# A change to a kernel

A Trainium2 kernel in raw Bass. Each change is traced through the code before it is run; then its result is given, and at the end why.

## The inputs

From the reference program:

~~~python
D_MODEL = 2048
BATCH = 1
SEQ = 256
DEPTH = 1
HEAD_DIM = 64
N_MIXERS = 4
GROUP_WIDTH = D_MODEL // N_MIXERS
N_HEADS = GROUP_WIDTH // HEAD_DIM
NSA_KV_HEADS = 2
NSA_GQA = N_HEADS // NSA_KV_HEADS
CMP_LEN = 32
CMP_STRIDE = 16
SLC_LEN = 64
SLC_TOP = 16
WINDOW = 512
FORCE_BONUS = 1.0e3
N_BUCKETS = 32
MAX_DISTANCE = 1024
CONV_W = 3
CHUNK = 128
Q_BLOCK = 128
D_FF = -(-8 * D_MODEL // (3 * 256)) * 256
NEG_INF = -1.0e30
A_Q_COLS = N_HEADS * HEAD_DIM
A_KV_COLS = 6 * NSA_KV_HEADS * HEAD_DIM
A_GATE_COLS = 3 * N_HEADS
B_COLS = 3 * GROUP_WIDTH
C_COLS = 2 * GROUP_WIDTH
D_COLS = 3 * GROUP_WIDTH
SPLIT_POINTS = (A_Q_COLS, A_Q_COLS + A_KV_COLS, A_Q_COLS + A_KV_COLS + A_GATE_COLS, A_Q_COLS + A_KV_COLS + A_GATE_COLS + B_COLS, A_Q_COLS + A_KV_COLS + A_GATE_COLS + B_COLS + C_COLS)
W_IN_COLS = SPLIT_POINTS[-1] + D_COLS
DEPTH_2 = 2
GRID_W = 64
N_MIXERS_2 = 2
BLOCK_Q = 128
ROPE_THETA = 10000.0
RMS_EPS = 1e-6
LN_EPS = 1e-5
A_HEADS = 16
A_KV_HEADS = 4
def setup_inputs(seed=0):
    out = dict(first_inputs(seed))
    for name, value in second_inputs(seed + 1).items():
        if name != "x":
            out[name + "_2"] = value
    return out
def setup_inputs(seed=0):
    import zlib
    import numpy as np
    out = dict(_drawn_inputs(seed))
    spreads = {}
    factors = {'q_gain': 4.786, 'k_gain': 4.59, 'attn_q_gain_2': 23.227, 'attn_k_gain_2': 25.2}
    for name, (base, spread) in spreads.items():
        noise = np.random.default_rng([zlib.crc32(name.encode()), seed]).standard_normal(out[name].shape)
        drawn = base * np.exp(spread * noise) if base else spread * noise
        out[name] = __import__('jax').numpy.asarray(drawn.astype(out[name].dtype))
    for name, factor in factors.items():
        out[name] = (out[name] * factor).astype(out[name].dtype)
    return out
~~~

## The kernel

This version passes the check below. Parts that the changes do not touch are left out, as marked.

~~~python
import math
from contextlib import ExitStack
import numpy as np
import concourse.bass as bass
from concourse import mybir
F32 = mybir.dt.float32
F32R = mybir.dt.float32r
ALU = mybir.AluOpType
ACT = mybir.ActivationFunctionType
AX = mybir.AxisListType.X
P = 128
T = 256
# ... lines 13 to 17 left out
CK = 4
# ... lines 19 to 22 left out
NH = 8
NG = 2
GW = D // 4
NCMP = 15
# ... lines 27 to 49 left out
def two_blocks(nc, A, out):
# ... lines 51 to 60 left out
    raw = at("raw", 0, [P, RAWS, CK, W])
# ... lines 62 to 67 left out
    ident, ntri, nones, triu = (cst[:, n, :] for n in range(4))
# ... lines 69 to 73 left out
    sqT = at("sqT", R0 + 16 * KB, [P, 2, CK, T])
    sqs = at("sqs", R0 + 24 * KB, [P, CK, T])
# ... lines 76 to 89 left out
    bias = at("bias", MS + 8 * KB, [P, NH, T + 32])
# ... lines 91 to 97 left out
    qZ = at("qZ", PJ + 12 * KB, [P, NH, T])
    TQ = at("TQ", R0, [P, J, W])
# ... lines 100 to 106 left out
    PcT = at("PcT", R0 + 22 * KB, [P, 2 * NH, P])
# ... lines 108 to 184 left out
    bank = [b[:, :] for b in psd]
# ... lines 186 to 193 left out
    pcm = at("pcm", R0 + 30 * KB, [P, 2 * NH, 16])
# ... lines 195 to 206 left out
    act_c, dve_c, pool_c = sem("act_chain"), sem("dve_chain"), sem("pool_chain")
    ret_c, reta_c = sem("ret_chain"), sem("reta_chain")
    x_in = [sem(f"x_in{n}") for n in range(FB + 1)]
    w_first, x_act, x_dve, ssx_ps = sem("w_first"), sem("x_act"), sem("x_dve"), sem("ssx_ps")
# ... lines 211 to 217 left out
    cs_full, cs_sub, cs_exp, pc_ready, pc_T, pcT_out = (
        sem(x) for x in ("cs_full", "cs_sub", "cs_exp", "pc_ready", "pc_T", "pcT_out"))
# ... lines 220 to 247 left out
        def link(self, ins):
            ins.then_inc(self.s, 1)
            self.n += 1
            self.eng.wait_ge(self.s, self.base + self.n)
    def half_no(ph, c, hf, i):
        before, per = PLAN[ph][:2]
# ... lines 254 to 265 left out
        before, per, _, _, _ = PLAN[ph]
# ... lines 267 to 371 left out
    X_AT = {0: [("kt", n) for n in range(4)], 2: [("kt", n) for n in range(4, 8)], 5: [("sq", 0)],
            6: [("kt", n) for n in range(8, 12)], 7: [("sq", 1)], 8: [("sq", 2)], 9: [("kt", n) for n in range(12, 16)],
            11: [("sq", 3)]}
    X_DONE = {step: n + 1 for n, step in enumerate(step for p in sorted(X_AT) for step in X_AT[p])}
# ... lines 376 to 383 left out
    NU = 2 * NH
# ... lines 385 to 396 left out
    OUT2 = [(0, 0), (0, 1), (0, 2), (1, 0), (1, 1), (1, 2), (0, 3), (1, 3)] + [(b, cc) for b in (2, 3) for cc in range(4)]
# ... lines 398 to 402 left out
    def _(sp):
# ... lines 404 to 412 left out
        for c in range(1, 4 * NB1):
            b, cc = where1(c)
            col, n, _ = BLOCKS1[b]
            if c in (2, 4, 5):
                n_ = {2: 1, 4: 2, 5: 3}[c]
                ks = slice(CK * n_, CK * n_ + CK)
                sp.dma_start(xT[:, ks, :], A["x_t"][:, ks, :]).then_inc(x_in[n_ + 1], 16)
            load(sp, "in1", c, [(0, n, chunk(A["w_in"][0], cc, col, n))])
# ... lines 421 to 428 left out
        for b, (kind, g) in enumerate(BLOCKS2):
            for cc in range(4):
                load(sp, "in2", 4 * b + cc, [(0, W, chunk(A["attn_w_in_2"][0], cc, COL2[kind] + g * W))])
        for c in range(16):
            b, cc = OUT2[c]
            load(sp, "out2", c, [(0, W, chunk(A["attn_w_out_2"][0], cc, b * W))])
# ... lines 435 to 454 left out
    def _(pool):
        ch = Chain(pool, pool_c)
# ... lines 457 to 477 left out
        pool.wait_ge(nsa_pv, NH)
# ... lines 479 to 548 left out
    def _(act):
        ch = Chain(act, act_c)
# ... lines 551 to 566 left out
        def x_square(cc):
            if cc >= 2:
                act.wait_ge(x_dve, X_DONE["sq", cc - 2])
            act.activation(sqT[:, cc % 2, :, :], xT[:, CK * cc:CK * cc + CK, :], ACT.Square).then_inc(x_act, 1)
# ... lines 571 to 583 left out
        def squares(n):
# ... lines 585 to 587 left out
            act.sem_inc(g_sq, 1)
# ... lines 589 to 591 left out
        def mix_at(p):
# ... lines 593 to 661 left out
            for k in range(NH):
# ... lines 663 to 707 left out
        def x1_squares(b):
# ... lines 709 to 711 left out
            act.sem_inc(x1_sq, 1)
        for b in range(FB):
            for h in range(8):
                split_hi(act, "out1", 4 * b + h // 2, h % 2)
                if b == 0:
# ... lines 717 to 721 left out
                    if h == 3:
                        act.wait_ge(oc_ready, NH)
# ... lines 724 to 883 left out
                if not first or h >= 8:
                    split_hi(act, "ret", h // 2, h % 2, i=i)
                if first and h == 14:
                    act.wait_ge(dist_in, 48)
                    rc_.link(act.activation(lg[:, 1, :], lg[:, 0, :], ACT.Exp, scale=-math.log(2.0)))
                    rc_.link(act.activation(lg[:, 2, :], lg[:, 1, :], ACT.Copy, scale=-1.0, bias=1.0))
                    act.activation(lg[:, 5, :], lg[:, 2, :], ACT.Ln).then_inc(lg1, 1)
                if first and h >= 16 and h % 4 == 0:
                    m = h // 4 - 4
                    act.wait_ge(mt_ready, m + 1)
                    act.activation(MM[:, m, :, :], mt[:, m % 2, :].rearrange("p (s t) -> p s t", s=2), ACT.Exp).then_inc(mm_ready, 1)
                if p == 11:
                    block_done(act, "ret", 12 * e + 3, i)
                    B = BLK["ret"] + 3 * e
                    if not first or e:
                        act.wait_ge(tb_done, i * 4 + (TB["ret"] + 2 * e))
                    for j in range(J):
                        act.activation(xr[:, j, :], ACC[B % 2][j], ACT.Copy).then_inc(acc_out[B % 2], 1)
                if p == 17:
                    for j in range(J):
                        act.wait_ge(r_T, i * 4 + (2 * e + j + 1))
                        v = bank[4 + j].rearrange("p (k d t) -> p k d t", k=2, d=2)
                        act.activation(rTH[:, 0, :, j * P:(j + 1) * P], v[:, 0, :, :], ACT.Copy).then_inc(r_Tout, 1)
                        act.activation(rTH[:, 1, :, j * P:(j + 1) * P], v[:, 1, :, :], ACT.Copy, scale=RD ** -0.5).then_inc(r_Tout, 1)
                if p == 19:
                    block_done(act, "ret", 12 * e + 7, i)
                    B = BLK["ret"] + 3 * e + 1
                    if not first or e:
                        act.wait_ge(r_out, i * 2 + e)
                    for j in range(J):
                        act.activation(vH[:, j, :], ACC[B % 2][j], ACT.Copy).then_inc(r_vH, 1)
                if p == 20:
                    act.wait_ge(r_prod, i * 2 + (e + 1))
                    act.activation(SMH[:, :, :], SM[:, :, :], ACT.Copy).then_inc(r_SMH, 1)
                if h == 24 or (h == 0 and not first):
                    rstd_(brs, r_ms, i * 2 + e, r_rs)
                    table_silu()
                if h == 27:
                    gate(0, 0)
                if h == 31:
                    tr(0, 0)
                if h == 3 and not first:
                    gate(1, -1)
                if h == 7 and not first:
                    tr(1, -1)
        RETA = (3, 2)
        rc_ = Chain(act, reta_c)
        ret(0, rc_, True)
        assert rc_.n == RETA[0], rc_.n
        with act.Fori(1, RH // 2) as i:
            rc_.base, rc_.n = i * RETA[1] + (RETA[0] - RETA[1]), 0
            ret(i, rc_, False)
            assert rc_.n == RETA[1], rc_.n
        last = RH // 2
        for b in range(FB):
            for h in range(16):
                split_hi(act, "out3", 8 * b + h // 2, h % 2)
                if b == 0 and h == 0:
                    rstd(brs, r_ms, RH, r_rs)
                    table_silu()
                if b == 0 and h == 3:
                    block_done(act, "ret", 23, last - 1)
                    B = BLK["ret"] + 5
                    for j in range(J):
                        act.activation(gR[:, j, :], ACC[B % 2][j], ACT.Silu).then_inc(acc_out[B % 2], 1)
                    table_exp()
                if b == 0 and h == 7:
                    for j in range(J):
                        tr_act(act, TB["ret"] + 2 * RH - 2 + j, part(T2dH, RH - 1, j), (4, 6), j)
        for j in range(J):
            ln_rstd(1, j)
            for fb in range(j, FB):
                ln_scale(1, fb, j)
    @block.vector
    def _(dve):
        ch = Chain(dve, dve_c)
        tt, ts, stt = dve.tensor_tensor, dve.tensor_scalar, dve.scalar_tensor_tensor
        MUL, ADD, SUB, MAX, MIN = ALU.mult, ALU.add, ALU.subtract, ALU.max, ALU.min
        def x_lo_of(kt):
            dve.wait_ge(x_act, X_DONE["kt", kt])
# ... lines 964 to 970 stand in the diff
        sq = TQ[0:NCMP, 0, 0:P].rearrange("p (g d) -> p g d", g=NG)
        def mix_ms(n):
            g = MIX[n][0]
            dve.wait_ge(g_sq, n + 1)
            ts(grs[:, 2 * g:2 * g + 2], gss[:, 2 * g:2 * g + 2], 1.0 / GW, RMS_EPS, MUL, ADD).then_inc(g_ms, 1)
        def mix_norm(n):
            g, src = MIX[n]
            dve.wait_ge(g_rs, n + 1)
            if n == 0:
                dve.wait_ge(gg_in, 16)
            for j in range(J):
                stt(src[:, j, :], src[:, j, :], grs[:, 2 * g + j:2 * g + j + 1], gB[:, g * W:(g + 1) * W], MUL, MUL).then_inc(mixed_ready, 1)
        def mix_at(p):
            if p == 18:
                dve.wait_ge(sg_in, 32)
                dve.wait_ge(rest_in, 16)
                for n in range(2):
                    tt(WT[n][:, :, :], WT[n][:, :, :], rep(triu, 0, 4), MUL).then_inc(sg_ready, 1)
            if p == 27:
                dve.wait_ge(acc_out[0], 4)
                dve.wait_ge(acc_out[1], 2)
                ch.link(tt(TQ[:, :, :], Aq[:, :, :], Aq[:, :, :], MUL))
                ch.link(tt(TK[:, 0, :, :], ks, ks, MUL))
                ch.link(tt(TK[:, 1, :, :], kw, kw, MUL))
                ch.link(dve.tensor_reduce(nss[:, 0:16], heads(TQ[:, :, :], HD), AX, ADD))
                ch.link(dve.tensor_reduce(nss[:, 16:24], TK[:, :, :, :].rearrange("p k j (h d) -> p (k j h) d", d=HD), AX, ADD))
                ts(ntmp, nss, 1.0 / HD, RMS_EPS, MUL, ADD).then_inc(nsa_ms, 1)
            if p == 28:
                dve.wait_ge(nsa_rs, 1)
                ch.link(tt(heads(Aq[:, :, :], HD), heads(Aq[:, :, :], HD), rep(ntmp[:, 0:16], 1, HD), MUL))
                for j in range(J):
                    tt(TQ[:, j, :].rearrange("p (r g d) -> p g r d", r=4, g=NG), Aq[:, j, :].rearrange("p (g r d) -> p g r d", r=4, g=NG),
                       rep(rep(qg8, 0, 4), 0, NG), MUL).then_inc(nsa_qk, 1)
            if p == 29:
                for i in range(2):
                    zb = bank[4 + i]
                    dve.wait_ge(z_T, i + 1)
                    tt(zz[0:HD, i, :, :].rearrange("p g (n l) -> p (g n) l", l=CS), zb[0:HD, :].rearrange("p (n l) -> p n l", l=CS),
                       rep(posT[0:HD, i * CL:i * CL + CS], 0, NG * T // CS), ADD).then_inc(zz_ready, 1)
                    for g in range(NG):
                        tt(zz[HD:P, i, g, 0:T - CS].rearrange("p (n l) -> p n l", l=CS),
                           zb[HD:P, g * T + CS:(g + 1) * T].rearrange("p (n l) -> p n l", l=CS),
                           rep(posT[HD:P, i * CL + CS:(i + 1) * CL], 0, NCMP), ADD).then_inc(zz_ready, 1)
            if p == 30:
                for n, src in enumerate((ks, kw)):
                    tt(TK[:, n, :, :].rearrange("p j (h d) -> p j h d", d=HD), src.rearrange("p j (h d) -> p j h d", d=HD),
                       rep(ntmp[:, 16 + 4 * n:20 + 4 * n].rearrange("p (j h) -> p j h", j=J), 2, HD), MUL).then_inc(dve_c, 1)
                ch.n += 2
                dve.wait_ge(dve_c, ch.n)
                kf = TK[:, :, :, :].rearrange("p k j (h d) -> p (k j h) d", d=HD)
                tt(kf, kf, rep(kg, 0, 8), MUL).then_inc(nsa_qk, 1)
                dve.wait_ge(gexp, 1)
                ch.link(ts(gsig, gtmp, 1.0, None, ADD))
                ch.link(dve.reciprocal(gsig, gsig))
            if p == 35:
                dve.wait_ge(cmp2, 1)
                ch.link(dve.tensor_copy(kcv, bank[6][0:NCMP, 0:2 * HD].rearrange("p (g d) -> p g d", g=NG)))
                dve.wait_ge(qk_T, 3)
                ch.link(tt(sq, kcv, kcv, MUL))
                ch.link(dve.tensor_reduce(cmx[0:NCMP, 0:2], sq, AX, ADD))
                ts(cmx[0:NCMP, 0:2], cmx[0:NCMP, 0:2], 1.0 / HD, RMS_EPS, MUL, ADD).then_inc(kc_ms, 1)
            if p == 36:
                dve.wait_ge(kc_rs, 1)
# ... lines 1034 to 1040 stand in the diff
                        hs, n = slice(4 * g, 4 * g + 4), T + 16 * j
                        sc = bank[6 + g][:, 0:128].rearrange("p (h j n) -> p h j n", j=J, n=16)
                        tt(pcm[:, :, :].rearrange("p (h j) n -> p h j n", j=J)[:, hs, j, 0:NCMP], sc[:, :, j, 0:NCMP],
                           bias[:, hs, n:n + NCMP], ADD).then_inc(dve_c, 1)
                ch.n += 4
                dve.wait_ge(dve_c, ch.n)
                ch.link(dve.tensor_reduce(cmx, pcm[:, :, 0:NCMP], AX, MAX))
                ch.link(ts(cmx, cmx, 0.1 * NEG, None, MAX))
                tt(pcm[:, :, 0:NCMP], pcm[:, :, 0:NCMP], rep(cmx, 1, NCMP), SUB).then_inc(cs_sub, 1)
            if p == 41:
                dve.wait_ge(cs_exp, 1)
                ch.link(dve.tensor_reduce(csum, pcm[:, :, 0:NCMP], AX, ADD))
                ch.link(ts(csum, csum, 1e-30, None, MAX))
                ch.link(dve.reciprocal(csum, csum))
                ch.link(tt(crw.rearrange("p (h j) -> p h j", j=J), csum.rearrange("p (h j) -> p h j", j=J),
                           gv[:, :, :, 0].rearrange("p j h -> p h j"), MUL))
                tt(pcm[:, :, 0:NCMP], pcm[:, :, 0:NCMP], rep(crw, 1, NCMP), MUL).then_inc(pc_ready, 1)
            u = p - U0 - 2
            if 0 <= u < NU:
                dve.wait_ge(s_full, u + 1)
                if u >= 4:
                    dve.wait_ge(p_T, u - 3)
                c, pb = 2 * (u % 4), PB[:, u // 2 % 2, u % 2, :]
                for j, (a, z) in enumerate(SW):
                    dve.tensor_tensor_reduce(pb[:, a:z], ubank(u)[:, a:z], bias[:, u // 2, T - z + a:T], 1.0, 3 * NEG, ADD, MAX,
                                             nmx[:, c + j:c + j + 1]).then_inc(dve_c, 1)
                ch.n += 2
                dve.wait_ge(dve_c, ch.n)
                ts(nmx[:, c:c + 2], nmx[:, c:c + 2], -1.0, None, MUL).then_inc(s_max, 1)
            u = p - U0 - 3
            if 0 <= u < NU:
                c = 2 * (u % 4)
                dve.wait_ge(s_exp, 2 * u + 2)
                ch.link(dve.reciprocal(nsum[:, c:c + 2], nsum[:, c:c + 2]))
                ch.link(tt(nrw[:, c:c + 2], nsum[:, c:c + 2], gv[:, :, u // 2, 1 + u % 2], MUL))
                for j, (a, z) in enumerate(SW):
                    pb = PB[:, u // 2 % 2, u % 2, a:z]
                    ts(pb, pb, nrw[:, c + j:c + j + 1], None, MUL).then_inc(p_norm, 1)
            if p == Z0:
                dve.wait_ge(msk_in, 32)
            for k in range(NH):
                if p == Z0 + 2 * k + 6:
                    dve.wait_ge(d_arg, k + 1)
                    if k >= 2:
                        dve.wait_ge(d_pv, k - 1)
                    tt(AR[:, k % 2, :], zbank(k)[:, 0:384], cap3[:, :], MIN).then_inc(d_cap, 1)
                if p == Z0 + 2 * k + 3:
                    dve.wait_ge(d_log, k + 1)
                    lb = LB[:, k % 2, :]
                    ch.link(stt(lb, zbank(k)[:, 0:384], 0.0, lb, MAX, ADD))
                    tt(lb, lb, msk3[:, :], MUL).then_inc(d_sp, 1)
            if p == U0 + 24:
                mix_ms(0)
            if p == U0 + 26:
                mix_norm(0)
            if p == 60:
                dve.wait_ge(acc_out[0], 6)
                dve.wait_ge(acc_out[1], 4)
                tt(Bh[:, :, :], Bc[:, :, :], Bh[:, :, :], MUL).then_inc(conv_c, 1)
            if p == CONV:
                dve.wait_ge(cw_in, 16 * 5)
                tt(yb[:, :, :], z2[:, :, :], rep(cwB[:, 0, :], 0, J), MUL).then_inc(conv_c, 1)
            if p == CONV + 2:
                tt(z1[:, :, :], z1[:, :, :], rep(cwB[:, 1, :], 0, J), MUL).then_inc(conv_c, 1)
            if p == CONV + 4:
                dve.wait_ge(conv_c, 3)
                tt(yb[:, :, :], yb[:, :, :], z1[:, :, :], ADD).then_inc(conv_c, 1)
            if p == CONV + 6:
                tt(Bh[:, :, :], Bh[:, :, :], rep(cwB[:, 2, :], 0, J), MUL).then_inc(conv_c, 1)
            if p == CONV + 8:
                dve.wait_ge(conv_c, 5)
                tt(yb[:, :, :], yb[:, :, :], Bh[:, :, :], ADD).then_inc(conv_c, 1)
            if p == CONV + 10:
                dve.wait_ge(acc_out[0], 10)
                dve.wait_ge(conv_c, 6)
                tt(Bb[:, :, :], Bb[:, :, :], yb[:, :, :], MUL).then_inc(ob_ready, 1)
            if p == 81:
                mix_ms(1)
            if p == 83:
                mix_norm(1)
            if p == 84:
# ... lines 1122 to 1125 left out
                ts(brs, bag.rearrange("p (j k) -> p j k", j=J)[:, :, 1], LN_EPS, None, ADD).then_inc(cv_ms, 1)
# ... lines 1127 to 1130 left out
        def sgu_out():
            dve.wait_ge(acc_out[0], 12)
            for h in range(NH):
# ... lines 1134 to 1136 left out
                stt(u, bank[4 + h // 4][:, (h % 4) * P:(h % 4 + 1) * P].rearrange("p (j d) -> p j d", j=J), sgubT[:, h:h + 1], u,
                    ADD, MUL).then_inc(oc_ready, 1)
# ... lines 1139 to 1144 left out
        for b in range(NB1):
            for h in range(8):
# ... lines 1147 to 1150 left out
                if p == 14:
                    dve.wait_ge(ssx_ps, 1)
                    ts(rstd1, bank[5][:, 0:J], -1.0 / D, RMS_EPS, MUL, ADD).then_inc(ms1, 1)
# ... lines 1154 to 1158 left out
        def x1_block(b):
# ... lines 1160 to 1165 left out
            for j in range(J):
                tt(x1b[:, b % 2, j, :], ACC[B % 2][j], xrb[:, b % 2, j, :], ADD).then_inc(acc_out[B % 2], 1)
# ... lines 1168 to 1202 left out
        def ffn(f, first):
            for h in range(16):
# ... lines 1205 to 1207 left out
                if first and h == 3:
                    dve.wait_ge(x1_sq, FB)
                    ch.link(dve.tensor_reduce(rstd2, ss1.rearrange("p (j f) -> p j f", j=J), AX, ADD))
                    ts(rstd2, rstd2, 1.0 / D, RMS_EPS, MUL, ADD).then_inc(ms2, 1)
# ... lines 1212 to 1226 left out
        def x2_block(b):
# ... lines 1228 to 1233 left out
            for j in range(J):
                tt(x2b[:, j, :], ACC[B % 2][j], xr2[:, j, :], ADD).then_inc(acc_out[B % 2], 1)
# ... lines 1236 to 1248 left out
        def max_of(u):
            dve.wait_ge(a_S, u + 1)
            c = 2 * (u % 2)
            dve.tensor_reduce(nmx[:, c:c + 2], bank[6].rearrange("p (j s) -> p j s", j=J), AX, MAX, negate=True).then_inc(a_max, 1)
# ... lines 1253 to 1261 left out
        def in2_at(p):
# ... lines 1263 to 1271 left out
            for n, (b, e, kind, g) in enumerate(ROT):
                C_, S_ = (tabs[2 * (kind == "k") + m][:, :, :] for m in range(2))
                if p == e + 1:
                    dve.wait_ge(q_sq, n + 1)
                    ch.link(dve.tensor_reduce(nsx, heads(tb[:, :, :], P), AX, ADD))
                    ts(nrx, nsx, 1.0 / AD, RMS_EPS, MUL, ADD).then_inc(q_ms, 1)
# ... lines 1278 to 1293 left out
                if p == e + 4:
                    dve.wait_ge(rot_c, 4 + 5 * n + 5)
                    tt(ta[:, :, :], ta[:, :, :], tb[:, :, :], ADD).then_inc(rot, 1)
# ... lines 1297 to 1314 left out
        def ln_block(ph, dst, res, res_in, b, c):
# ... lines 1316 to 1318 left out
            for j in range(J):
                stt(dst[:, j, b * W:(b + 1) * W], res[:, b % 2, j, :], ALPHA, ACC[B % 2][j], MUL, ADD).then_inc(acc_out[B % 2], 1)
# ... lines 1321 to 1324 left out
        def ln_sum(L, j):
# ... lines 1326 to 1333 left out
            stt(d, res[:, b % 2, j, :], ALPHA, ACC[B % 2][j], MUL, ADD).then_inc(acc_out[B % 2], 1)
# ... lines 1335 to 1337 left out
            ts(brs[:, j:j + 1], bag[:, 2 * j + 1:2 * j + 2], LN_EPS, None, ADD).then_inc(ln_ms, 1)
# ... lines 1339 to 1345 left out
        def ln_finish(L, fb, j):
# ... lines 1347 to 1349 left out
            stt(d, d, brs[:, j:j + 1], Bv[:, cs_], MUL, ADD).then_inc(ready, 1)
# ... lines 1351 to 1353 left out
        def ln_affine(L, fb, j, scaled):
# ... lines 1355 to 1359 left out
            tt(d, d, Bv[:, cs_], ADD).then_inc(ready, 1)
# ... lines 1361 to 1402 left out
        def ret(i, rc_, first):
            def stats(n):
# ... lines 1405 to 1411 left out
                rc_.link(tt(mean, v[:, 1, :], v[:, 4, :], ADD))
                rc_.link(tt(dif, v[:, 1, :], v[:, 4, :], SUB))
                rc_.link(tt(brs, v[:, 2, :], v[:, 5, :], ADD))
                rc_.link(ts(mean, mean, 0.5, None, MUL))
                rc_.link(tt(dif, dif, dif, MUL))
                rc_.link(ts(dif, dif, 0.25, LN_EPS, MUL, ADD))
                stt(brs, brs, 1.0 / RV, dif, MUL, ADD).then_inc(r_ms, 1)
# ... lines 1419 to 1438 left out
            for h in range(48):
# ... lines 1440 to 1443 left out
                if first and h == 14:
                    dve.wait_ge(lg1, 1)
                    y, u, d_, e_, l_ = (lg[:, n, :] for n in range(1, 6))
                    rc_.link(ts(d_, u, -1.0, 1.0, MUL, ADD))
                    rc_.link(ts(e_, d_, 0.0, None, ALU.is_equal))
                    rc_.link(tt(d_, d_, e_, ADD))
# ... lines 1450 to 1454 left out
                if first and h >= 15 and h % 4 == 3 and h < 15 + 4 * RH:
# ... lines 1456 to 1460 left out
                    stt(b_, dneg[:, :, :].rearrange("p s t -> p (s t)"), lg[:, 5, RH + m:RH + m + 1], b_, MUL, ADD).then_inc(mt_ready, 1)
                if p == 12:
# ... lines 1463 to 1474 left out
                    tt(xr[:, :, :], xr[:, :, :], rb[:, :, :], ADD).then_inc(r_rot, 1)
# ... lines 1476 to 1484 left out
                    for j in range(J):
                        dve.wait_ge(r_vH, i * 4 + (2 * e + j + 1))
                        tt(vL[:, j, :], ACC[B % 2][j], vH[:, j, :].bitcast(F32), SUB).then_inc(acc_out[B % 2], 1)
                if p == 21:
                    dve.wait_ge(r_SMH, hd + 1)
                    tt(SML[:, :, :], SM[:, :, :], SMH[:, :, :].bitcast(F32), SUB).then_inc(r_SM, 1)
                if p == 20:
                    dve.wait_ge(r_S, hd + 1)
                    if first:
                        dve.wait_ge(mm_ready, hd + 1)
                    M_ = MM[:, bass.ds(hd, 1), :, :].rearrange("p h s t -> p (h s) t") if not isinstance(i, int) else MM[:, hd, :, :]
                    tt(SM[:, :, :], bank[6].rearrange("p (s t) -> p s t", s=2), M_, MUL).then_inc(r_prod, 1)
                if h == 23:
                    stats(hd)
                if h == 24:
                    norm(i * 2)
                if h == 28:
                    gate(i * 2, 0, 0)
                if first and h == 30:
                    dve.wait_ge(x3_st, 16)
                if h == 31:
                    tr(0, 0)
                if h == 47:
                    if first:
                        dve.wait_ge(mm_ready, RH)
                    stats(hd)
                if not first:
                    if h == 0:
                        norm(i * 2 - 1)
                    if h == 4:
                        gate(i * 2 - 1, 1, -1)
                    if h == 7:
                        tr(1, -1)
        RET = (8 + 8 + 10 + 16, 10 + 16)
        rc_ = Chain(dve, ret_c)
        ret(0, rc_, True)
        assert rc_.n == RET[0], rc_.n
        with dve.Fori(1, RH // 2) as i:
            rc_.base, rc_.n = i * RET[1] + (RET[0] - RET[1]), 0
            ret(i, rc_, False)
            assert rc_.n == RET[1], rc_.n
        for b in range(FB):
            for h in range(16):
                split_lo(dve, "out3", 8 * b + h // 2, h % 2)
                if b == 0 and h == 0:
                    dve.wait_ge(r_rs, RH)
                    for j in range(J):
                        ts(oR[:, j, :], bank[(7, 5)[j]], bag[:, 2 * j:2 * j + 1], brs[:, j:j + 1], SUB, MUL).then_inc(r_norm, 1)
                if b == 0 and h == 4:
                    B = BLK["out3"] - 1
                    dve.wait_ge(r_norm, 2 * RH)
                    dve.wait_ge(acc_out[B % 2], 2 * (B // 2) + 2)
                    for j in range(J):
                        tt(oR[:, j, :], oR[:, j, :], gR[:, j, :], MUL).then_inc(r_og, 1)
                if b == 0 and h == 7:
                    for j in range(J):
                        tr_dve(dve, TB["ret"] + 2 * RH - 2 + j, part(T2dH, RH - 1, j), part(T2dL, RH - 1, j), (4, 6), j)
                if b and h == 3:
                    ln_block("out3", X4, xr4, xr4_in, b - 1, 8 * b - 1)
        ln_sum(1, 0)
        ln_shift(1, 0)
        dve.wait_ge(ln_in, 64)
        for fb in range(FB):
            ln_affine(1, fb, 0, fb + 1)
        ln_sum(1, 1)
        ln_center(1, 0, 1)
        ln_shift(1, 1)
        ln_finish(1, 0, 1)
        for fb in range(1, FB):
            ln_affine(1, fb, 1, FB + fb)
    @block.tensor
    def _(pe):
        mm = pe.matmul
        def half1(p):
            c, hf = p // 2, p % 2
            b, cc = where1(c)
            if b == 0:
                pe.wait_ge(x_dve, X_DONE["kt", CK * cc + HALF * hf + HALF - 1])
            products(pe, "in1", c, hf, T1H, T1L, CK * cc, b, BLOCKS1[b][1], cc == 0 and hf == 0, cc == 3 and hf == 1)
        def x_sums():
# ... lines 1565 to 1572 stand in the diff
            o = ubank(u)
            if u >= 2:
                pe.wait_ge(s_max, u - 1)
            mm(o[:, 0:P], qZ[:, h, 0:P], kT[:, kind, 0:P], start=True, stop=True)
            mm(o[:, P:3 * P], qZ[:, h, P:T], kT[:, kind, :], start=True, stop=True).then_inc(s_full, 1)
        def prob_T(u):
            pe.wait_ge(p_norm, 2 * u + 2)
            if u:
                pe.wait_ge(pT_out, u)
            for n in range(3):
                m = pe.transpose(bank[6][:, n * P:(n + 1) * P], PB[:, u // 2 % 2, u % 2, n * P:(n + 1) * P], ident)
            m.then_inc(p_T, 1)
        def values(h):
            g = h // 4
            pe.wait_ge(pT_out, 2 * h + 2)
            if h == 4:
                pe.wait_ge(nsa_o, 1)
            for j in range(J):
                o = bank[7][:, head_cols(h, j)]
                mm(o, PcT[:, 2 * h + j, :], VRC[:, g, :], start=True, stop=False)
                for kind in range(2):
                    for s in range(j + 1):
                        n, v = j + s, (Akv[:, s, 6 * HD:8 * HD], Akw[:, s, 2 * HD:4 * HD])[kind]
                        m = mm(o, PT[:, h % 2, kind, n * P:(n + 1) * P], v[:, g * HD:(g + 1) * HD], start=False,
                               stop=kind == 1 and s == j)
            m.then_inc(nsa_pv, 1)
        def stick_z(k):
            o, dq = zbank(k), dqZ[k % 2]
            if k == 0:
                pe.wait_ge(dT_out, 8)
            if k == 2:
                pe.wait_ge(pT_out, NU)
            if k >= 3:
                pe.wait_ge(d_cap, k - 2)
            mm(o[:, 0:T], dkT[:, k // 2, 0:P], dq[:, k // 2, :], start=True, stop=False, skip_group_check=True)
            mm(o[:, T:T + P], dkT[:, k // 2, P:T], dq[:, k // 2, P:T], start=False, stop=False,
               skip_group_check=True).then_inc(z_full, 1)
        def stick_sums(k):
            o, s_ = zbank(k), LB[:, k % 2, :]
            pe.wait_ge(d_sp, k + 1)
            mm(o[:, 0:T], ntri, s_[:, 0:T], start=False, stop=False, skip_group_check=True)
            mm(o[:, P:T], nones, s_[:, T:T + P], start=False, stop=False, skip_group_check=True)
            mm(o[:, T:T + P], ntri, s_[:, T:T + P], start=False, stop=True, skip_group_check=True).then_inc(d_arg, 1)
        def stick_values(h):
            pe.wait_ge(d_a, h + 1)
            if h == 0:
                pe.wait_ge(nsa_o, 2)
                pe.wait_ge(acc_out[1], 8)
            if h == 4:
                pe.wait_ge(d_o, 1)
            a, vs = AR[:, h % 2, :], slice(h * HD, (h + 1) * HD)
            mm(bank[7][:, head_cols(h, 0)], a[:, 0:P], Dv[:, 0, vs], start=True, stop=True)
            mm(bank[7][:, head_cols(h, 1)], a[:, P:T], Dv[:, 0, vs], start=True, stop=False)
            mm(bank[7][:, head_cols(h, 1)], a[:, T:T + P], Dv[:, 1, vs], start=False, stop=True).then_inc(d_pv, 1)
        def mix_at(p):
            if p == 27:
                pe.wait_ge(zd_ready, 2)
                for i in range(2):
                    for g in range(NG):
                        for j in range(J):
                            o = (2 * g + j) * P
                            m = pe.transpose(bank[4 + i][:, o:o + P], zd[:, j, 2 * i + g, :, :].rearrange("p n d -> p (n d)"), ident)
                    m.then_inc(z_T, 1)
            if p == 29:
                pe.wait_ge(nsa_qk, 2)
                for j in range(J):
                    for r in range(4):
                        m = pe.transpose(bank[6 + j][:, r * P:(r + 1) * P], TQ[:, j, r * P:(r + 1) * P], ident)
                    m.then_inc(qk_T, 1)
            if p == 31:
                pe.wait_ge(nsa_qk, 3)
                pe.wait_ge(zz_ready, 6)
                pe.wait_ge(w1_in, 80)
                pe.wait_ge(rest_in, 16)
                for kind in range(2):
                    for j in range(J):
                        o = (2 * kind + j) * P
                        m = pe.transpose(bank[4][:, o:o + P], TK[:, kind, j, :], ident)
                m.then_inc(qk_T, 1)
                for i in range(2):
                    for l in range(CS):
                        m = mm(bank[5][0:HD, 32 * i:32 * i + 2 * NCMP], w1s[:, i, l, :], zz[:, i, :, l:l + CS * (NCMP - 1) + 1:CS],
                               start=l == 0, stop=l == CS - 1)
                m.then_inc(cmp1, 1)
            if p == 33:
                pe.wait_ge(hT_ready, 1)
                pe.wait_ge(qkT_out, 5)
                for i in range(2):
                    for g in range(NG):
                        o = (2 * i + g) * HD
                        m = mm(bank[6][0:NCMP, o:o + HD], hT[0:HD, (2 * i + g) * NCMP:(2 * i + g + 1) * NCMP], w2s[:, i, :], start=True, stop=True)
                m.then_inc(cmp2, 1)
# ... lines 1665 to 1673 stand in the diff
                m.then_inc(cs_full, 1)
            for n in range(4):
                if p == 41 + n // 2:
                    pe.wait_ge(pc_ready, 1)
                    if n >= 2:
                        pe.wait_ge(pcT_out, n - 1)
                    for u in range(4 * n, 4 * n + 4):
                        m = pe.transpose(bank[6 + n % 2][0:NCMP, (u % 4) * P:(u % 4 + 1) * P], pcm[:, u, 0:NCMP], ident)
                    m.then_inc(pc_T, 1)
            if p == U0 + 3:
                pe.wait_ge(pcT_out, 4)
            if 0 <= p - U0 < NU:
                scores(p - U0)
            if 0 <= p - U0 - 3 < NU:
                prob_T(p - U0 - 3)
            for h in range(NH):
                if p == U0 + 2 * h + 6:
                    values(h)
            for n in range(4):
                if p == U0 + 18 + 2 * (n // 2):
                    if n == 0:
                        pe.wait_ge(s_exp, 2 * NU)
                        pe.wait_ge(acc_out[1], 6)
                    if n == 2:
                        pe.wait_ge(acc_out[0], 8)
                    if n >= 2:
                        pe.wait_ge(dT_out, 2 * (n - 1))
                    for r in range(4):
                        m = pe.transpose(bank[4 + n % 2][:, r * P:(r + 1) * P], (Dq, Dk)[n // 2][:, n % 2, r * P:(r + 1) * P], ident)
                    m.then_inc(d_T, 1)
            for k in range(NH):
                if p == Z0 + 2 * k + 8:
                    stick_values(k)
                if p == Z0 + 2 * k + 4:
                    stick_sums(k)
                if p == Z0 + 2 * k:
                    stick_z(k)
            if p == 87:
                pe.wait_ge(d_cap, NH)
                pe.wait_ge(cv_ready, 2)
                pe.wait_ge(sg_ready, 2)
                for h in range(NH):
                    m = mm(bank[4 + h // 4][:, (h % 4) * P:(h % 4 + 1) * P], WT[h // 4][:, h % 4, :], Cv[:, :, h * HD:(h + 1) * HD], start=True, stop=True)
                    if h % 4 == 3:
                        m.then_inc(sgu_full, 1)
        def mix_tr(h):
            for n in range(8):
                if h == MIX_TR[n]:
                    if n in (1, 2):
                        pe.wait_ge(tb_done, TB["mix"] + n)
                    if n == 3:
                        pe.wait_ge(d_o, 2)
                    if n > 3:
                        pe.wait_ge(tb_done, TB["mix"] + n - 1)
                    pe.wait_ge(mixed_ready, n + 1)
                    src = MIX[n // 2][1][:, n % 2, :]
                    for a in range(4):
                        m = pe.transpose(bank[mix_bank(n)][:, a * P:(a + 1) * P], src[:, a * P:(a + 1) * P], ident)
                    m.then_inc(tb_full, 1)
        for p in range(8 * NB1):
            half1(p)
            if p == 12:
                x_sums()
            mix_at(p)
            mix_tr(p - 8 * NB1)
        def x1_tr(b):
            pe.wait_ge(xg2, b + 1)
            for j in range(J):
                tr_pe(pe, TB["out1"] + 2 * b + j, xgb[:, b % 2, j, :], k=j)
        for b in range(FB):
            for h in range(8):
                if b == 0:
                    mix_tr(h)
                    if h % 2 == 0:
                        pe.wait_ge(tb_done, TB["mix"] + h + 2)
                products(pe, "out1", 4 * b + h // 2, h % 2, T2aH, T2aL, 4 * MIX[h // 2][0], BLK["out1"] + b, W, h == 0, h == 7)
                if b and h == 5:
                    x1_tr(b - 1)
        def ffn(f, first):
            for h in range(16):
# ... lines 1754 to 1783 left out
        def in2_at(p):
# ... lines 1785 to 1792 left out
            for g in range(AKV):
                for a in range(4):
                    u = 4 * g + a
                    if p == S_AT[g] + 3 * a:
# ... lines 1797 to 1802 left out
                        for j in range(J):
                            m = mm(bank[6][:, j * T:(j + 1) * T], qTa[:, g % 2, a, j * P:(j + 1) * P], kTa[:, g, :], start=True, stop=True)
# ... lines 1805 to 1812 left out
                    if p == S_AT[g] + 3 * a + 6:
# ... lines 1814 to 1819 left out
                        for j in range(J):
                            for s in range(2):
                                m = mm(bank[5][:, j * P:(j + 1) * P], PTa[:, u % 2, s, j * P:(j + 1) * P], vA[:, s, g * P:(g + 1) * P],
# ... lines 1823 to 1838 left out
        for c, (b, cc) in enumerate(OUT2):
            if b == FB - 1 and cc >= 2:
                continue
            for hf in range(2):
                if hf == 0 and b == 0 and cc != 1:
                    pe.wait_ge(tb_done, TB["in2"] + (4, None, 6, 8)[cc])
                products(pe, "out2", c, hf, T2cH, T2cL, 4 * cc, BLK["out2"] + b, W, cc == 0 and hf == 0, cc == 3 and hf == 1)
# ... lines 1846 to 1882 left out
        def ret(i, first):
# ... lines 1884 to 1889 left out
            for h in range(48):
# ... lines 1891 to 1901 left out
                if p == 18:
                    pe.wait_ge(r_TL, hd * 4 + 4)
                    for s in range(2):
                        for dc in range(2):
                            o, ks = bank[6][:, s * T:(s + 1) * T], slice(s * P, (s + 1) * P)
                            mm(o, rTH[:, 1, dc, ks], rTH[:, 0, dc, :], start=dc == 0, stop=False)
                            mm(o, rTH[:, 1, dc, ks], rTL[:, 0, dc, :], start=False, stop=False)
                            m = mm(o, rTL[:, 1, dc, ks], rTH[:, 0, dc, :], start=False, stop=dc == 1)
                    m.then_inc(r_S, 1)
                if p == 21:
# ... lines 1912 to 1915 left out
                    for j in range(J):
                        for s in range(2):
                            o, js = bank[(7, 5)[j]], slice(j * P, (j + 1) * P)
                            mm(o, SMH[:, s, js], vH[:, s, :], start=s == 0, stop=False)
                            mm(o, SMH[:, s, js], vL[:, s, :], start=False, stop=False)
                            m = mm(o, SML[:, s, js], vH[:, s, :], start=False, stop=s == 1)
# ... lines 1922 to 1948 left out
def layouts(given):
# ... lines 1950 to 1956 left out
    rel = given["rel_table"].reshape(32, NH)
# ... lines 1958 to 1975 left out
    before = (p[:, None] < p[None, :]).astype(f)
# ... lines 1977 to 2008 left out
~~~

## The check

Each version is built for the chip and then run in the instruction-level simulator with its race detector on. The run must end, and the outputs must be finite and agree with the reference within bounds. A version can fail by a data race, a semaphore race, a deadlock, NaN or inf, wrong values, a read of memory that it has not written, or a refusal by the build. The simulator fills memory that was never written with NaN and refuses most reads of bytes that still belong to an earlier tile.

## Change 1, to the kernel above

~~~diff
--- before.py
+++ after.py
@@ -964,7 +964,20 @@
             stt(T1L[:, kt, :], xT[:, kt, :], gT[:, kt:kt + 1], T1H[:, kt, :].bitcast(F32), MUL, SUB).then_inc(x_dve, 1)
         def x_sum(cc):
             dve.wait_ge(x_act, X_DONE["sq", cc])
-            dve.tensor_reduce(sqs[:, cc, :], sqT[:, cc % 2, :, :].rearrange("p k t -> p t k"), AX, ADD).then_inc(x_dve, 1)
+            a, b, total, pair = sqT[:, cc % 2, 0:2, :], sqT[:, cc % 2, 2:4, :], sqs[:, 0:2, :], sqs[:, 2:4, :]
+            if cc == 0:
+                tt(total, a, b, ADD).then_inc(x_dve, 1)
+                return
+            tt(pair, a, b, ADD).then_inc(dve_c, 1)
+            ch.n += 1
+            if cc < CK - 1:
+                dve.sem_inc(x_dve, 1)
+            dve.wait_ge(dve_c, ch.n)
+            if cc == 1:
+                dve.wait_ge(x_dve, X_DONE["sq", 0])
+            ch.link(tt(total, total, pair, ADD))
+            if cc == CK - 1:
+                tt(sqs[:, 0, :], sqs[:, 0, :], sqs[:, 1, :], ADD).then_inc(x_dve, 1)
         ks, kw = Akv[:, :, 256:384], Akw[:, :, 0:128]
         gv = gsig.rearrange("p (j h k) -> p j h k", j=J, h=NH)
         kcv = KVC[:, :, :]
@@ -1034,7 +1047,7 @@
                 ch.link(tt(sq, kcv, rep(cmx[0:NCMP, 0:2], 1, HD), MUL))
                 tt(sq, sq, rep(kg[0:NCMP, :], 0, NG), MUL).then_inc(kcn_ready, 1)
             if p == 40:
-                dve.wait_ge(cs_full, 1)
+                dve.wait_ge(cs_full, 2)
                 dve.wait_ge(bias_in, 16)
                 for g in range(NG):
                     for j in range(J):
@@ -1565,8 +1578,7 @@
             pe.wait_ge(x_dve, X_DONE["sq", CK - 1])
             pe.wait_ge(rest_in, 16)
             for j in range(J):
-                for cc in range(CK):
-                    m = mm(bank[5][:, j:j + 1], sqs[:, cc, j * P:(j + 1) * P], nones[:, 0:1], start=cc == 0, stop=cc == CK - 1)
+                m = mm(bank[5][:, j:j + 1], sqs[:, 0, j * P:(j + 1) * P], nones[:, 0:1], start=True, stop=True)
             m.then_inc(ssx_ps, 1)
         def scores(u):
             h, kind = u // 2, u % 2
@@ -1665,9 +1677,9 @@
             if p == 36:
                 pe.wait_ge(kcn_ready, 1)
                 pe.transpose(bank[7][:, 0:NCMP], TQ[0:NCMP, 0, 0:P], ident[0:NCMP, 0:NCMP]).then_inc(kc_T, 1)
-            if p == 38:
+            if p in (37, 38):
                 pe.wait_ge(kcT_out, 2)
-                for h in range(NH):
+                for h in range(4 * (p - 37), 4 * (p - 37) + 4):
                     for j in range(J):
                         o = bank[6 + h // 4][:, (2 * h + j) % 8 * 16:(2 * h + j) % 8 * 16 + NCMP]
                         m = mm(o, qZ[:, h, j * P:(j + 1) * P], kcT[:, 0:NCMP], start=True, stop=True)
~~~

### Trace

1. The diff, hunk by hunk.
- DVE `x_sum(cc)`: the `tensor_reduce` into `sqs[:, cc, :]` becomes adds over `sqT[:, cc % 2]`, `sqs[:, 0:2]` and `sqs[:, 2:4]`, with `dve_c`, `ch.n`, `x_dve` and a new `dve.sem_inc(x_dve, 1)`.
- DVE p == 40: the `cs_full` threshold goes from 1 to 2.
- PE `x_sums`: one matmul per j over `sqs[:, 0]`, into `bank[5][:, j:j+1]`.
- PE p in (37, 38): the compressed scores are split, heads 0..3 at p = 37 and heads 4..7 at p = 38, in banks 6 and 7.

2. The counts of `x_dve`. `X_DONE` numbers the steps in sorted order: kt0..3 are 1..4, kt4..7 are 5..8, sq0 is 9, kt8..11 are 10..13, sq1 is 14, sq2 is 15, kt12..15 are 16..19 and sq3 is 20. The new `x_sum` gives one increment per call: cc = 0 through `tt(total, a, b, ADD).then_inc(x_dve, 1)`, cc = 1 and 2 through `dve.sem_inc(x_dve, 1)`, cc = 3 through the last `tt`. The total stays 20, so the wait at `X_DONE["sq", CK - 1]` can be met.

3. Arithmetic and shapes. Each of `a`, `b`, `total` and `pair` is [P, 2, T]. For cc = 0, total = k0+k2 and k1+k3. For cc = 1, 2, 3, pair receives the same kind of sums and total += pair. At cc = 3 `sqs[:, 0]` takes both halves of total. So column t of `sqs[:, 0]` holds all sixteen squares per partition, and `nones` sums it over partitions as before. All operands are F32 SBUF tensors at partition 0, legal for VectorE. Values agree.

4. The `sqs` hazards. At cc = 1, does `tt(total, total, pair, ADD)` read total before cc = 0 has written it? `dve.wait_ge(x_dve, X_DONE["sq", 0])` is meant to cover it, at 9; cc = 0 increments on completion and only the eight kt steps come before it. Pair is covered by `dve.wait_ge(dve_c, ch.n)`. At cc = 2, pair is rewritten only after cc = 1's `ch.link` waited for the add that read it. At cc = 3, `ch.link` waits before the last add reads total. Those close.

5. The `sqT` hazard. `sqT` has two slots. ACT writes slot `cc % 2` and guards reuse with `act.wait_ge(x_dve, X_DONE["sq", cc - 2])`. Slot 1 is written by `x_square(1)`, read by DVE `x_sum(1)`, and rewritten by `x_square(3)` once `x_dve` is 14. Slot 0 is rewritten by `x_square(2)` at 9, which comes from a completion increment on the cc = 0 add: sound.

6. What supplies 14 now? For cc = 1 the order on DVE is:
`tt(pair, a, b, ADD).then_inc(dve_c, 1)`
`dve.sem_inc(x_dve, 1)`
`dve.wait_ge(dve_c, ch.n)`
The increment is a separate instruction issued after the add and before the wait for it. Does it imply that the add has finished reading? The Trainium skill's PSUM page says semaphore ops are sequencer-only, that the sequencer waits for earlier instructions only to be dispatched, and that an increment on such an instruction is not a completion signal; it says to attach the update to the producing instruction or to put it on a drain. Here the add's own update goes to `dve_c`, which ACT does not wait on in the printed guard.

7. Followed to the failure. Suppose `x_dve` is 13 with kt11 done. DVE waits `x_act` at 14, dispatches the pair add over 2 × 256 = 512 fp32 elements per partition, and the sequencer raises `x_dve` to 14 while the add streams. `x_square(3)` passes its guard and, with its other conditions met, may write `sqT[:, 1, :, :]` while the add reads the same 4 × 256 elements. The later `dve.wait_ge(dve_c, ch.n)` holds DVE only; it gives nothing to ACT. The printed guard for this reuse is that one `x_dve` wait. Any further wait in ACT's caller is left out, but `x_square` is written to rely on its own guard.

8. Is there another order through `x_dve` itself? Increments 15 onward come after the `dve_c` wait, but the ACT threshold is 14, so it need not see them. Hence the read by `x_sum(1)` and the write by `x_square(3)` are unordered. It is a write after read on SBUF.

9. A side effect on counts. `dve.sem_inc` may also fire before kt11's `stt` completes, since the `x_act` wait does not wait for DVE. Then `x_dve` could be 13 with kt11 unfinished. This needs kt11's short `stt` still running after ACT's later square of 1024 elements per partition has completed, so it is less likely to be met. The cc = 2 increment at 15 is early as well, but no further `sqT` rewrite follows it.

10. `x_sums`. The wait at 20 follows the last add's completion increment. For j = 0 and 1, `start=True, stop=True` writes separate columns of bank 5; the second start clears written-bits, not data, and nothing accumulates. `m.then_inc(ssx_ps, 1)` is kept. Closes.

11. Split scores. At p = 37, h = 0..3 gives `bank[6]`, columns (2h+j) % 8 × 16 = 0..112; at p = 38, h = 4..7 gives `bank[7]` with the same columns. Both wait `kcT_out` at 2, so the bank 7 transpose has been taken out. Bank 6 held `kcv`, read at p = 35 before `kcn_ready`, on which PE waited at p = 36. `qZ` and `kT` were gated by `qkT_out` at 5. `m.then_inc(cs_full, 1)` fires twice and DVE waits for 2 before reading either bank. The producer of `kcT_out` lies in left-out lines, so its step cannot be checked; the wait comes one step earlier than before, and nothing printed makes a cycle of it.

12. Weighing. The score split and the sums hold on what is printed. The certain fault is the placement of `dve.sem_inc(x_dve, 1)` before `dve.wait_ge(dve_c, ch.n)`: slot 1 of `sqT` is released while VectorE may still be reading it. The same early increment could also disturb the meaning of 13, a semaphore fault ranked second. The forecast is a data race between the pair add of cc = 1 and ACT's `x_square(3)`.

Verdict before the run: it fails with a data race (chance of passing: 10 in 100).

### Result

The version failed with a semaphore race.

~~~text
SemaphoreRace: DVE (I-3384) increments semaphore 124:x_dve from 13 to 14 and is not ordered after Activation (I-1019)'s wait for it >= 9, which can be met by DVE (I-3369) (incremented it to 9) and also by this update: on hardware the wait may pass after either.
~~~

## Trying a fix

ACT's wait for `x_dve` at 9 guards `x_square(2)`. I-3369 is the `cc == 0` add, which gives 9. I-3384 is `dve.sem_inc(x_dve, 1)` of `cc == 1`, which gives 14. VectorE has waited only for `x_act` at 14 by then, and ACT's square of `cc = 1` stands before the wait for 9, so the increment is ordered after neither that wait nor the completion increments 9 to 13. As a sequencer update it can run ahead of them, counted as one of the first nine. Before the change, 14 rode on `tensor_reduce`. The inserted `sem_inc` is the fault; at `cc == 2` it slips alike. A repair needs a completion increment on the pair add, which also ends the read of `sqT` before release. Moving `sem_inc` below the waits leans on more indirect ordering.

~~~diff
--- before.py
+++ after.py
@@ -969,11 +969,9 @@
                 tt(total, a, b, ADD).then_inc(x_dve, 1)
                 return
-            tt(pair, a, b, ADD).then_inc(dve_c, 1)
-            ch.n += 1
             if cc < CK - 1:
-                dve.sem_inc(x_dve, 1)
-            dve.wait_ge(dve_c, ch.n)
-            if cc == 1:
-                dve.wait_ge(x_dve, X_DONE["sq", 0])
+                tt(pair, a, b, ADD).then_inc(x_dve, 1)
+                dve.wait_ge(x_dve, X_DONE["sq", cc])
+            else:
+                ch.link(tt(pair, a, b, ADD))
             ch.link(tt(total, total, pair, ADD))
             if cc == CK - 1:
~~~

Counts 14 and 15 now come from the pair adds' completions, as they came from the reductions before. VectorE's wait at `X_DONE["sq", cc]` covers the pair and, at 14, the `cc == 0` total; the last call still gives 20. `dve_c` and `ch.n` drop by the same two. The wait cannot block, since all its increments precede it on VectorE. The remaining risk is the split scores, whose `kcT_out` producer is not printed. Chance of passing: 86 in 100.

The patched version passed the check.

The run confirms that the patched version passes the check, though it was not run on a chip. The patch cures the fault, and the halving adds and the split scores stay. No run tested the split alone. "At `cc == 2` it slips alike" holds only for that call's own pair add, which its `sem_inc` may overtake. By then VectorE has waited for the pair add of `cc == 1`, which comes after the steps that give 1 to 13, so that increment cannot stand in for an earlier one. "A repair needs a completion increment" is too strict: a `sem_inc` placed below the wait for `dve_c` would also follow the completion of the pair add (not run). "The wait cannot block" is true of a deadlock only: VectorE still waits there for the pair add, as it did on `dve_c`. `act.sem_inc(g_sq, 1)` and `act.sem_inc(x1_sq, 1)` are also free-standing, but the lines before them are left out.

## Why change 1 failed

The rule comes from the Trainium skill's PSUM page: a sequencer instruction waits only for earlier ones to be dispatched, so its increment, with no wait or drain before it that covers them, signals no completion. It applies to the count as well as to the data. In the first kernel every printed `x_dve` increment rode on a VectorE instruction, which ordered it after the ones before. A chip could be harmed: ACT may overwrite `sqT` while VectorE reads it (not run).

The trace in hindsight. Step 5 went wrong. It called the guard at 9 sound because it "comes from a completion increment on the cc = 0 add", and assumed that only that add could supply the ninth count. Step 6 then established that the `sem_inc` runs ahead of engine completions, but the result was never carried back to the threshold of 9.

Step 4 has the same gap for VectorE's own wait at 9: its claim that only eight kt steps come before the add's increment overlooks the free-standing one. Only its reason fails: `dve.wait_ge(dve_c, ch.n)` stands before that wait and holds VectorE until the pair add, queued behind the `cc == 0` add, has finished, so `total` is written before it is read. Step 8 looked only at increments after 14. Step 9 saw that counts could be wrong but tested only 13 and called the case less likely. Step 12 then ranked the semaphore fault second, so the verdict was right to expect a failure from this line but named a data race where the check reported a semaphore race.

The data race of steps 6 and 7 follows from the same line, yet the message does not report it. The patched version lacks both faults, since the increment rides on the add.

To carry over. When an increment moves from an engine instruction to a free-standing `sem_inc` on a counted semaphore, test every threshold still pending at that point, not only the one the increment was meant to reach: it can stand in for an earlier completion that has not landed.
